# A change to a kernel

A Trainium2 kernel in Tile. Each change is traced through the code before it is run; then its result is given, and at the end why.

## The inputs

From the reference program:

~~~python
D_MODEL = 1024
BATCH = 1
SEQ = 1024
DEPTH = 1
GRID_W = 64
CTX_LEN = 256
RMS_EPS = 1e-6
SHORT_CONV = 3
D_HYENA = 512
HYENA_ORDER = 2
HYENA_EMB_BANDS = 16
HYENA_EMB_DIM = 1 + 2 * HYENA_EMB_BANDS
HYENA_FILTER_HIDDEN = 64
HYENA_DECAY_TARGET = 1e-2
HYENA_MIN_DECAY = math.log(HYENA_DECAY_TARGET) / 1.5
HYENA_MAX_DECAY = math.log(HYENA_DECAY_TARGET) / 0.3
MLSTM_HEADS = 4
MLSTM_HEAD_DIM = 128
D_MLSTM = MLSTM_HEADS * MLSTM_HEAD_DIM
MLSTM_CHUNK = 128
N_BRANCHES = 2
HY_COLS = (HYENA_ORDER + 1) * D_HYENA
ML_COLS = 4 * D_MLSTM
GATE_COLS = 4 * MLSTM_HEADS
MERGE_COLS = N_BRANCHES * D_MODEL
ML_START = HY_COLS
GATE_START = ML_START + ML_COLS
MERGE_START = GATE_START + GATE_COLS
D_IN_PROJ = MERGE_START + MERGE_COLS
N_EXPERTS = 16
EC_CAPACITY_FACTOR = 2
D_FF_EXPERT = 2 * D_MODEL
kernel_name = 'hybrid_hyena_mlstm_ecmoe_dit_layer'
~~~

The reference program's inputs, by name, type and shape:

~~~text
x: float32 [1, 1024, 1024]
c: float32 [1, 1024]
ctx: float32 [1, 256, 1024]
c_ctx: float32 [1024]
w_ada: float32 [1, 1024, 6144]
b_ada: float32 [1, 6144]
norm_mix_g: float32 [1, 1024]
norm_ffn_g: float32 [1, 1024]
w_in: float32 [1, 1024, 5648]
b_in: float32 [1, 5648]
hy_conv: float32 [1, 3, 1536]
hy_f_w1: float32 [1, 33, 64]
hy_f_b1: float32 [1, 64]
hy_f_w2: float32 [1, 64, 64]
hy_f_b2: float32 [1, 64]
hy_f_w3: float32 [1, 64, 2048]
hy_skip: float32 [1, 2, 512]
ml_conv: float32 [1, 3, 1024]
ml_norm_g: float32 [1, 512]
w_branch_hy: float32 [1, 512, 1024]
w_branch_ml: float32 [1, 512, 1024]
w_out: float32 [1, 1024, 1024]
w_router: float32 [1, 1024, 16]
w_exp1: float32 [1, 16, 1024, 2048]
w_exp3: float32 [1, 16, 1024, 2048]
w_exp2: float32 [1, 16, 2048, 1024]
final_norm_g: float32 [1024]
~~~

## The kernel

This version passes the check below. Parts that the changes do not touch are left out, as marked.

~~~python
import math
from contextlib import ExitStack
import numpy as np
import concourse.bass as bass
import concourse.tile as tile
from concourse import mybir
from concourse._compat import with_exitstack
F32 = mybir.dt.float32
F32R = mybir.dt.float32r
I32 = mybir.dt.int32
U32 = mybir.dt.uint32
BF16 = mybir.dt.bfloat16
AF = mybir.ActivationFunctionType
OP = mybir.AluOpType
AX = mybir.AxisListType
PSUM = bass.MemoryType.PSUM
DRAM = bass.MemoryType.DRAM
D = 1024
L = 1024
LC = 256
DH = 512
NE = 16
CAP = 128
DFF = 2048
EPS = 1e-6
MAGIC = 12582912.0
TWO_PI_A = 6.28125
TWO_PI_B = 2.0 * math.pi - 6.28125
QSCALE = 128.0 ** -0.5
NEG = -(2.0 ** 60)
C_ID = 0
C_MF = 128
C_MB = 256
C_DF = 384
C_DB = 394
C_SEL = 404
C_SELT = 408
C_END = 448
def constants():
    f8 = np.float64
    order = np.concatenate([np.arange(0, L, 2), np.arange(1, L, 2)])
    t = np.linspace(0.0, 1.0, L, dtype=np.float32)[:, None]
    bands = np.linspace(1e-4, 15, 16, dtype=np.float32)[None, :]
    ang = (np.float32(2.0 * math.pi / L) * np.arange(L, dtype=np.float32)[:, None]) * bands
    z = np.concatenate([t, np.cos(ang), np.sin(ang)], axis=-1).astype(np.float32)
    zT = np.ascontiguousarray(z[order].T)
    deltas = np.abs(np.linspace(math.log(1e-2) / 1.5, math.log(1e-2) / 0.3, DH, dtype=np.float32))
    dec = np.exp(-t.astype(f8) * deltas.astype(f8)[None, :]).astype(np.float32)[order]
    ms = np.concatenate([np.arange(0, 512, 2), np.arange(1, 512, 2)])
    w = np.pi * np.outer(order.astype(f8), 2 * ms.astype(f8) + 1) / 2048.0
    ftab = np.stack([np.cos(w), np.sin(w)]).astype(np.float32)
    th = np.pi * np.outer(2 * ms.astype(f8) + 1, 2 * ms.astype(f8) + 1) / 4096.0
    pq = np.stack([np.cos(th) + np.sin(th), np.cos(th) - np.sin(th)]).astype(np.float32)
    cst = np.zeros((128, C_END), np.float32)
    cst[:, C_ID:C_ID + 128] = np.eye(128)
    s_, t_ = np.meshgrid(np.arange(128), np.arange(128), indexing="ij")
    cst[:, C_MF:C_MF + 128] = np.where(s_ <= t_, 0.0, NEG)
    cst[:, C_MB:C_MB + 128] = np.where(s_ >= t_, 0.0, NEG)
    fo = list(range(10))
    bo = [1, 0] + list(range(9, 1, -1))
    for p in range(40):
        cst[p, C_DF + fo.index(p // 4)] = 1.0
        cst[p, C_DB + bo.index(p // 4)] = 1.0
        cst[p, C_SEL + p % 4] = 1.0
        cst[p % 4, C_SELT + p] = 1.0
    return {"zT": zT, "dec": dec, "ftab": ftab, "pq": pq, "cst": cst}
@with_exitstack
def layer_kernel(ctx: ExitStack, tc: tile.TileContext, A: dict, out: bass.AP, dbg=None, stop=None):
    nc = tc.nc
    V, S, T, G, SY = nc.vector, nc.scalar, nc.tensor, nc.gpsimd, nc.sync
    A = dict(A)
    cp = ctx.enter_context(tc.tile_pool(name="const", bufs=1))
    wk = ctx.enter_context(tc.tile_pool(name="wk", bufs=2))
    pp = ctx.enter_context(tc.tile_pool(name="psum", bufs=8, space=PSUM))
    dr = ctx.enter_context(tc.tile_pool(name="dram", bufs=1, space=DRAM))
    def phase(st, name, side=None):
        pool = st.enter_context(tc.tile_pool(name=name, bufs=1, reuse_waits="tile", side=side))
        def alloc(shape, dt=F32, name=None, tag=None, bufs=1):
            return pool.tile(shape, dt, name=name, tag=tag or name, bufs=bufs)
        return alloc
    def ps(name="ps"):
        return pp.tile([128, 512], F32, name=name, tag="ps")
    def w2(shape, dt=F32, name="w"):
        return wk.tile(shape, dt, name=name, tag="w2", bufs=12)
    def sm(shape, name="sm"):
        return wk.tile(shape, F32, name=name, tag="sm", bufs=16)
    def sub_lo(lo, full, hi):
        V.tensor_tensor(lo, full, hi.bitcast(F32), op=OP.subtract)
    def split(hi, lo, src):
        S.copy(hi, src)
        sub_lo(lo, src, hi)
    def mm3(o, a, b, start, stop):
        T.matmul(o, a[0], b[0], start=start, stop=False)
        T.matmul(o, a[0], b[1], start=False, stop=False)
        T.matmul(o, a[1], b[0], start=False, stop=stop)
    def dump(name, ap):
        if dbg is not None and name in dbg:
            SY.dma_start(dbg[name], ap)
    def bcast_row(ap, n):
        return bass.AP(tensor=ap.tensor, offset=ap.offset, ap=[[0, 128], [1, n]])
    def flat(name):
        a = A[name]
        n = 1
        for s in a.shape:
            n *= s
        return bass.AP(tensor=a.tensor, offset=a.offset, ap=[[1, n]])
    def rows(name, off, n):
        f = flat(name)
        return bass.AP(tensor=f.tensor, offset=f.offset + off, ap=[[128, n], [1, 128]])
    x_d, ctx_d = A["x"][0], A["ctx"][0]
    w_in = A["w_in"][0]
    w_ada = A["w_ada"][0]
    K_d = dr.tile([2, 4, 512, 512], F32, name="K_d")
    eo_d = dr.tile([2, 4, 4, 128, 2, 128], F32, name="eo_d")
    x2c_d = dr.tile([512, 1024], F32, name="x2c_d")
    o_d = dr.tile([512, 1024], F32, name="o_d")
    ga_d = dr.tile([1024, 1024], F32, name="ga_d")
    mb_d = dr.tile([1024, 1024], F32, name="mb_d")
    k_d = dr.tile([10, 128, 4, 128], F32, name="k_d")
    q_d = dr.tile([10, 128, 4, 128], F32, name="q_d")
    v_d = dr.tile([1280, 512], F32, name="v_d")
    xn_d = dr.tile([1024, 1024], F32, name="xn_d")
    acc_d = dr.tile([1024, 1024], F32, name="acc_d")
    cst = cp.tile([128, C_END], F32, name="cst")
    SY.dma_start(cst, A["cst"])
    ident = cst[:, C_ID:C_ID + 128]
    R1 = w2([128, 128], name="R1")
    SY.dma_start(R1[0:48], rows("b_ada", 0, 48))
# ... lines 129 to 139 left out
    colv = cp.tile([128, 192], F32, name="colv")
# ... lines 141 to 145 left out
    def col(i):
        return colv[:, i:i + 1]
    one_t = cp.tile([128, 1], F32, name="one_t")
    V.memset(one_t, 1.0)
    idr = cp.tile([128, 128], F32R, name="idr")
    V.tensor_copy(idr, ident)
    onesr = cp.tile([128, 128], F32R, name="onesr")
    V.memset(onesr.bitcast(F32), 1.0)
    s_pad = cp.tile([128, 8, 32], F32, name="s_pad")
# ... lines 155 to 161 left out
    ada_d = dr.tile([2, 6144], F32, name="ada_d")
    adac = cp.tile([128, 3, 4, 4, 2], F32, name="adac")
# ... lines 164 to 185 left out
    def ada_col(which, r):
        g, q0 = which // 2, 2 * (which % 2)
        return adac[:, g, q0:q0 + 2, :, r]
    filt = {}
    def sine(dst, src, b):
        a = w2([64, 512], name="sn_a")
        V.tensor_scalar(a, src, b, None, op0=OP.add)
        k = w2([64, 512], name="sn_k")
        V.tensor_scalar(k, a, 1.0 / (2.0 * math.pi), MAGIC, op0=OP.mult, op1=OP.add)
        V.tensor_scalar(k, k, -MAGIC, None, op0=OP.add)
        V.scalar_tensor_tensor(a, k, -TWO_PI_A, a, op0=OP.mult, op1=OP.add)
        V.scalar_tensor_tensor(a, k, -TWO_PI_B, a, op0=OP.mult, op1=OP.add)
        V.tensor_scalar(a, a, 3.1415925, -3.1415925, op0=OP.min, op1=OP.max)
        S.activation(dst, a, AF.Sin)
    def filter_mlp(alA, alB):
        zt = alB([33, 1024], name="zt", tag="sset", bufs=8)
        SY.dma_start(zt, A["zT"])
        w1 = w2([33, 64], name="fw1")
        SY.dma_start(w1, A["hy_f_w1"][0])
# ... lines 205 to 207 left out
        for i, n in enumerate(("hy_f_b1", "hy_f_b2")):
            f = flat(n)
            SY.dma_start(bb[:, i:i + 1], bass.AP(tensor=f.tensor, offset=f.offset, ap=[[1, 64], [1, 1]]))
        w3 = [alB([64, 2, 512], name="fw3", tag="sset", bufs=8) for _ in range(2)]
        for o in range(2):
            SY.dma_start(w3[o], A["hy_f_w3"][0][:, o * 1024:(o + 1) * 1024].rearrange("p (d c) -> p d c", d=2))
        skip = alA([128, 2, 512], name="skip")
        SY.dma_start(skip.rearrange("p a b -> p (a b)"), bcast_row(flat("hy_skip"), 1024))
        h1 = alB([64, 1024], name="fh1", tag="sset", bufs=8)
        h2 = alB([64, 1024], name="fh2", tag="sset", bufs=8)
# ... lines 218 to 228 left out
        for o in range(2):
            sd = alB([64, 2, 512], name="w3sd", tag="sset", bufs=8)
            V.tensor_tensor(sd[:, 0, :], w3[o][:, 0, :], w3[o][:, 1, :], op=OP.add)
            V.tensor_tensor(sd[:, 1, :], w3[o][:, 0, :], w3[o][:, 1, :], op=OP.subtract)
            S.copy(whh[0:64, o], sd)
            S.copy(whh[64:128, o], sd)
            sub_lo(wll[:, o], sd, whh[0:64, o])
        S.copy(hl[0:64], h2)
        V.tensor_tensor(hl[64:128], h2, hl[0:64].bitcast(F32), op=OP.subtract)
        for o in range(2):
            p = ps()
            T.matmul(p, h2[:, 0:1].to_broadcast([64, 128]), w3[o][:, 1, :], start=True, stop=True)
            V.tensor_tensor(skip[:, o, :], skip[:, o, :], p, op=OP.subtract)
        S.mul(skip, skip, 1.0 / 2048.0)
        filt.update(hl=hl, whh=whh, wll=wll, skip=skip)
    def filter_tables(kind, al):
        th = []
        for i in range(2):
            hi = al([128, 4, 512], F32R, name=f"fthi{kind}", bufs=2)
            lo = al([128, 4, 512], F32R, name=f"ftlo{kind}", bufs=2)
            for j in range(4):
                raw = w2([128, 512], name="ftraw")
                r0 = (i * 4 + j) * 128
                SY.dma_start(raw, A["ftab"][kind, r0:r0 + 128, :])
                split(hi[:, j], lo[:, j], raw)
                yield
            th.append((hi, lo))
        filt["tab", kind] = th
    def filter_taps(u, al):
        kind, o, hf = u
        sets = [[al([128, 4, 256], F32R, name="fs", tag="sset", bufs=8) for _ in range(2)] for _ in range(2)]
        filt["taps", u] = sets
        hl, whh, wll = filt["hl"], filt["whh"], filt["wll"]
        cs = slice(hf * 256, (hf + 1) * 256)
        for j2 in range(4):
            p = ps()
# ... lines 265 to 269 left out
            f = w2([128, 2, 256], name="fsf")
            js = slice((j2 % 2) * 2, (j2 % 2) * 2 + 2)
            V.tensor_tensor(f, p.rearrange("p (j c) -> p j c", j=2), filt["dec"][j2 // 2][:, js, cs], op=OP.mult)
            hi, lo = sets[j2 // 2]
            split(hi[:, js], lo[:, js], f)
            yield
    def filter_dft(u):
        kind, o, hf = u
        cs = slice(hf * 256, (hf + 1) * 256)
        sets = filt["taps", u]
        r = 1.0 / 2048.0
        for mp in range(2):
# ... lines 282 to 303 left out
            for i in range(2):
                V.scalar_tensor_tensor(res[i], pv[1], sg[i], tmp, op0=OP.mult, op1=OP.add)
                G.dma_start(K_d[o, kind * 2 + i, mp * 256:(mp + 1) * 256, cs].rearrange("(m p) c -> p m c", p=128), res[i])
    def rsqrt(ss, n, inv):
        v = sm([128, n], name="rq_v")
        V.tensor_scalar(v, ss, inv, EPS, op0=OP.mult, op1=OP.add)
        r = sm([128, n], name="rq_r")
        S.activation(r, v, AF.Sqrt)
        V.reciprocal(r, r)
        V.tensor_tensor(v, v, r, op=OP.mult)
        V.tensor_tensor(v, v, r, op=OP.mult)
        V.tensor_scalar(v, v, -0.5, 1.5, op0=OP.mult, op1=OP.add)
        V.tensor_tensor(r, r, v, op=OP.mult)
        return r
    def rms_scale(xt, junk):
        ss = sm([128, 1], name="ss")
        S.activation(junk, xt, AF.Square, accum_out=ss)
        return rsqrt(ss, 1, 1.0 / D)
    def run(*gens):
        gens = [list(g) for g in gens]
        while gens:
            for g in list(gens):
                for _ in range(g[1]):
                    try:
                        next(g[0])
                    except StopIteration:
                        gens.remove(g)
                        break
# ... lines 332 to 337 left out
    filter_mlp(alA, alB)
    filt["dec"] = [alA([128, 4, 512], name="dec", bufs=2) for _ in range(2)]
    for i in range(2):
        SY.dma_start(filt["dec"][i], A["dec"][i * 512:(i + 1) * 512].rearrange("(j p) c -> p j c", p=128))
    ag0 = ada_group(0, lambda k: alada([128, 2048], name="wada", bufs=3))
    run((filter_tables(0, alC), 1))
# ... lines 344 to 355 left out
    AB = cp.tile([128, 2, 2, 8], F32, name="AB")
# ... lines 357 to 360 left out
    al1 = phase(sx1, "hx1", side="right")
    def normed_T(src, t0, n_tiles, r, hi_of, lo_of):
        n = n_tiles * 128
        xs = []
        for i in range(n_tiles):
            xt = al1([128, 1024], name="xt", bufs=4)
            SY.dma_start(xt, src[t0 + i * 128:t0 + (i + 1) * 128, :])
            xs.append(xt)
        for xt in xs:
            rs = rms_scale(xt, w2([128, 1024], BF16, name="junk"))
            V.tensor_scalar(xt, xt, rs, None, op0=OP.mult)
            yield
        for k in range(8):
            p = ps()
            for i, xt in enumerate(xs):
                T.transpose(p[:, i * 128:(i + 1) * 128], xt[:, k * 128:(k + 1) * 128], ident)
            hi, lo = hi_of(k), lo_of(k)
            S.activation(hi, p[:, 0:n], AF.Identity, scale=AB[:, r, 0, k:k + 1], bias=AB[:, r, 1, k:k + 1])
            f = w2([128, 512], name="hxf")
            V.tensor_scalar(f[:, 0:n], p[:, 0:n], AB[:, r, 0, k:k + 1], AB[:, r, 1, k:k + 1],
# ... lines 381 to 388 left out
    def hx_gen(th):
        return normed_T(x_d, th * 512, 4, 0, lambda k: hxt[th, 0, k // 4][:, k % 4], lambda k: hxt[th, 1, k // 4][:, k % 4])
# ... lines 391 to 406 left out
    def hx(k, o, n):
        th, o = o // 512, o % 512
        return hxt[th, 0, k // 4][:, k % 4, o:o + n], hxt[th, 1, k // 4][:, k % 4, o:o + n]
    p2 = ExitStack()
    al = phase(p2, "proj")
    def w4(shape, dt=F32, name="w4"):
        return al(shape, dt, name=name, tag="w4", bufs=4)
    def load_w(segs):
        n = sum(s[1] for s in segs)
        hi, lo = [], []
        for kh in range(2):
            raw = al([128, 4, 264], name="wraw", bufs=2)
            o = 0
            for c0, m in segs:
                SY.dma_start(raw[:, :, o:o + m], w_in[kh * 512:(kh + 1) * 512, c0:c0 + m].rearrange("(k p) n -> p k n", p=128))
                o += m
            h = al([128, 4, 264], F32R, name="whi", bufs=4)
            l = al([128, 4, 264], F32R, name="wlo", bufs=4)
            split(h[:, :, 0:n], l[:, :, 0:n], raw[:, :, 0:n])
            hi.append(h)
            lo.append(l)
        return hi, lo
    def proj_fm(w, j, dst, bias, n_tok, src, start=0):
        hi, lo = w
        for t0 in range(start, start + n_tok, 512):
            n = min(512, start + n_tok - t0)
            p = ps()
            for k in range(8):
                a = hi[k // 4][:, k % 4, j * 128:(j + 1) * 128], lo[k // 4][:, k % 4, j * 128:(j + 1) * 128]
                mm3(p[:, 0:n], a, src(k, t0, n), k == 0, k == 7)
            S.activation(dst[:, t0:t0 + n], p[:, 0:n], AF.Identity, bias=bias)
    def hcs(k, o, n):
        return hc[0][:, k, o:o + n], hc[1][:, k, o:o + n]
    def conv(dst, src, w3c, n_tok, rl):
        V.tensor_scalar(dst, src, w3c[1], None, op0=OP.mult)
        dv = dst.rearrange("p (r l) -> p r l", l=rl)
        sv = src.rearrange("p (r l) -> p r l", l=rl)
        V.scalar_tensor_tensor(dv[:, :, 1:], sv[:, :, :rl - 1], w3c[0], dv[:, :, 1:], op0=OP.mult, op1=OP.add)
        V.scalar_tensor_tensor(dv[:, :, :rl - 1], sv[:, :, 1:], w3c[2], dv[:, :, :rl - 1], op0=OP.mult, op1=OP.add)
    def mcv(j):
        return [col(c_mcv + i * 8 + j) for i in range(3)]
    def hcv(j):
        return [col(c_hcv + i * 12 + j) for i in range(3)]
    def to_chunks(dst_d, c0, j, cv, n_tok):
        G.dma_start(dst_d[c0:c0 + n_tok // 128, :, j, :].rearrange("c p t -> p c t"),
                    cv[:, 0:n_tok].rearrange("p (c t) -> p c t", t=128))
# ... lines 453 to 455 left out
    vbias = w4([128, 528], name="vbias")
    f = flat("b_in")
    SY.dma_start(vbias[:, 0:512], bcast_row(bass.AP(tensor=f.tensor, offset=f.offset + 2560, ap=[[1, 512]]), 512))
    SY.dma_start(vbias[:, 512:528], bcast_row(bass.AP(tensor=f.tensor, offset=f.offset + 3584, ap=[[1, 16]]), 16))
    blocks = ([[(2560, 264)], [(2824, 248), (3584, 16)]]
              + [[(c, 256)] for c in (2048, 2304, 1536, 1792, 0, 256, 512, 768, 1024, 1280, 3072, 3328)]
              + [[(3600 + 256 * b, 256)] for b in range(8)])
    loaded = []
    def block(b):
        while len(loaded) < min(b + 2, len(blocks)):
            loaded.append(load_w(blocks[len(loaded)]))
        return loaded[b]
    def v_tiles():
# ... lines 469 to 485 left out
    def qk_tiles():
        for j in range(8):
            w = block(2 + j // 2)
            isk = j < 4
            for (n_tok, src, rl, c0) in (((256, hcs, 256, 0), (1024, hx, 64, 2)) if isk else ((1024, hx, 64, 2),)):
                pb = w4([128, 1024], name="pb")
                proj_fm(w, j % 2, pb, col(c_bin + (16 + j if isk else 8 + j)), n_tok, src)
                cv = w4([128, 1024], name="cv")
                conv(cv[:, 0:n_tok], pb[:, 0:n_tok], mcv(4 + j if isk else j - 4), n_tok, rl)
                S.activation(cv[:, 0:n_tok], cv[:, 0:n_tok], AF.Silu)
                to_chunks(k_d if isk else q_d, c0, j % 4, cv, n_tok)
            yield
    hs = [al1([128, 2, 512], name="hs", tag="xt", bufs=4) for _ in range(4)]
    def hsv(c):
        return hs[c // 2][:, c % 2, :].rearrange("p (h e) -> p h e", h=4)
    gate = {}
    def ml_gates():
# ... lines 503 to 511 left out
        for dr_ in range(2):
# ... lines 513 to 523 left out
            M = alm([40, 128], name=f"M{dr_}")
# ... lines 525 to 606 left out
    v4 = lambda t: t.rearrange("p (h e) -> p h e", h=4)
    def ml_step(dr_, c, last):
        cols, gHL, mHL, pHL = gate[dr_]
        dl = selr[:, 4 * c:4 * c + 4].unsqueeze(2).to_broadcast([104, 4, 128])
# ... lines 611 to 684 left out
    def mlstm():
        fo = list(range(10))
        bo = [1, 0] + list(range(9, 1, -1))
        for i in range(10):
            for dr_, c in ((0, fo[i]), (1, bo[i])):
                yield from ml_step(dr_, c, i == 9)
    def proj_half(w, j, t0, bias):
        hi, lo = w
        p = ps()
        for k in range(8):
            a = hi[k // 4][:, k % 4, j * 128:(j + 1) * 128], lo[k // 4][:, k % 4, j * 128:(j + 1) * 128]
            mm3(p, a, hx(k, t0, 512), k == 0, k == 7)
        t = w2([128, 512], name="sg")
        S.activation(t, p, AF.Sigmoid, bias=bias)
        return t
# ... lines 700 to 728 left out
                def post(eo=eo, part=j // 4, jc=j % 4):
                    for x_ in range(2):
                        p = ps()
                        ev = eo[:, x_].rearrange("p r i -> p (r i)")
                        for tt in range(4):
                            T.transpose(p[:, tt * 128:(tt + 1) * 128], ev[:, tt * 128:(tt + 1) * 128], ident)
                        st = w2([128, 4, 128], name="eost")
                        S.copy(st.rearrange("p a b -> p (a b)"), p)
                        G.dma_start(eo_d[part, jc, :, :, x_, :].rearrange("t p c -> p t c"), st)
# ... lines 738 to 740 left out
    def interleave(ga, gb, na, nb):
        done = 0
        for i in range(nb):
            next(gb)
            while done < na and done * nb < (i + 1) * na:
                next(ga)
                done += 1
    def ada_rest():
        for g in (1, 2):
            for _ in ada_group(g, lambda k: al1([128, 2048], name="wada", tag=("hch", "hcl")[k % 2])):
                yield
# ... lines 752 to 757 left out
    def rest_tile():
        next(rs_)
        yield
        next(rs_)
        yield
        next(rs_, None)
        next(ar, None)
        yield
    yb = {}
    def head_norm():
        hss = sm([128, 32], name="hss")
        for c in range(8):
# ... lines 770 to 772 left out
            if c % 4 == 3:
                yield
        hrs = rsqrt(hss, 32, 1.0 / 128)
        for c in range(8):
            v = hsv(c)
# ... lines 778 to 780 left out
        for n in range(2):
            for h in range(4):
# ... lines 783 to 790 left out
                else:
                    t = w4([128, 2, 512], F32R, name="yb1")
                    hi, lo = t[:, 0], t[:, 1]
                split(hi, lo, ot)
                yb[n, h] = hi, lo
                if h % 2 == 1:
                    yield
    ml = mlstm()
    for _ in range(20):
        for _ in rest_tile():
            next(ml)
    if dbg is not None and "hs" in dbg:
        for i in range(4):
            SY.dma_start(dbg["hs"][:, 2 * i:2 * i + 2], hs[i])
# ... lines 805 to 817 left out
    def load_wml(b):
        raw = al([128, 4, 264], name="wraw", bufs=2)
        SY.dma_start(raw[:, :, 0:256], A["w_branch_ml"][0][:, b * 256:(b + 1) * 256].rearrange("(k p) n -> p k n", p=128))
        hi, lo = alw([128, 4, 256], F32R, name="wmh", bufs=2), alw([128, 4, 256], F32R, name="wml", bufs=2)
        split(hi, lo, raw[:, :, 0:256])
        wml.append((hi, lo))
    def ml_branch():
        for dt_, n in ([(d_, n) for d_ in range(4) for n in range(2)]
                       + [(d_, 0) for d_ in range(4, 8)] + [(d_, 1) for d_ in range(4, 8)]):
            b, o = dt_ // 2, (dt_ % 2) * 128
            w = block(18 + b)
            while len(wml) < min(b + 2, 4):
                load_wml(len(wml))
            sg = proj_half(w, dt_ % 2, n * 512, col(c_bmg + 8 + dt_))
            p = ps()
# ... lines 833 to 837 left out
    def pair(t):
        return t.rearrange("p (x c) -> p x c", x=2)
    def hyena_data(cg):
        De = al1([128, 2, 2, 2, 128], F32R, name="De", tag="xt", bufs=4)
        Do = al1([128, 2, 2, 4, 128], F32R, name="Do", tag=("hch", "hcl")[cg % 2])
        return (De[:, 0], De[:, 1]), (Do[:, 0], Do[:, 1])
    def hyena_fill(De, Do, tt, src):
        if tt < 2:
            split(De[0][:, tt], De[1][:, tt], src)
        else:
            split(Do[0][:, tt - 2, 0:3:2], Do[1][:, tt - 2, 0:3:2], src)
            for d_ in Do:
                G.tensor_scalar(d_[:, tt - 2, 3:0:-2], d_[:, tt - 2, 0:3:2].bitcast(F32), -1.0, None, op0=OP.mult)
    hdat = {}
    def load_eo(cg):
        D_ = hyena_data(cg)
        for i in range(2):
            eo = w2([128, 2, 2, 128], name="heo")
            SY.dma_start(eo.rearrange("p t x c -> p t (x c)"), eo_d[0, cg, 2 * i:2 * i + 2].rearrange("t p x c -> p t (x c)"))
            for t in range(2):
                hyena_fill(*D_, 2 * i + t, eo[:, t])
        hdat[cg] = D_
    def load_xe(cg):
        xe = al1([128, 4, 2, 128], name="hxe", tag="xt", bufs=4)
        SY.dma_start(xe.rearrange("p t x c -> p t (x c)"), eo_d[1, cg].rearrange("t p x c -> p t (x c)"))
        hdat[cg, "x"] = xe
    pqh, pql = [], []
    def hyena_pre():
        for i in range(2):
            pqh.append(al1([128, 4, 512], F32R, name="pqh", tag="hx00", bufs=2))
            pql.append(al1([128, 4, 512], F32R, name="pql", tag="hx01", bufs=2))
        load_eo(0)
        for m in range(4):
            ms_ = slice(m * 128, (m + 1) * 128)
            for i in range(2):
                raw = w2([128, 4, 128], name="pqraw")
                SY.dma_start(raw, A["pq"][i][:, ms_].rearrange("(j p) m -> p j m", p=128))
                split(pqh[i][:, :, ms_], pql[i][:, :, ms_], raw)
            yield
            if m == 1:
# ... lines 878 to 887 left out
    if stop == "mlstm":
        sx1.close()
        return
    late = phase(ctx, "late")
    pz, p3 = ExitStack(), ExitStack()
    alz = phase(pz, "z")
    zs = [alz([128, 2, 1024], F32R, name=f"z{i}") for i in range(4)]
    al = phase(p3, "hyena")
    def tab(which, odd, row, c0, c1):
        i = which ^ odd
        return pqh[i][:, row, c0:c1], pql[i][:, row, c0:c1]
    def hyena_group(cg):
        cs = slice(cg * 128, (cg + 1) * 128)
        De, Do = hdat[cg]
        for o in range(2):
            Yh = [al([128, 6, 128], F32R, name="Yh", bufs=8) for _ in range(4)]
            Yl = [al([128, 6, 128], F32R, name="Yl", bufs=8) for _ in range(4)]
            for mt in range(4):
                Kt = w2([128, 4, 128], name="Kt")
# ... lines 907 to 922 left out
                G.tensor_tensor(t1[:, 0], t1[:, 0], t2[:, 1], op=OP.add)
                V.tensor_tensor(t1[:, 1], t1[:, 1], t2[:, 0], op=OP.subtract)
                for y in (1, 0):
                    split(Yh[mt][:, 3 * y:3 * y + 2], Yl[mt][:, 3 * y:3 * y + 2], t1[:, y, ::-1])
                S.mul(Yh[mt][:, 2::3], Yh[mt][:, 0:4:3].bitcast(F32), -1.0)
                G.tensor_scalar(Yl[mt][:, 2::3], Yl[mt][:, 0:4:3].bitcast(F32), -1.0, None, op0=OP.mult)
            if o == 1:
                x2t = al([128, 1024], name="x2t", bufs=2)
                SY.dma_start(x2t, x2c_d[cs, :])
            yield
# ... lines 933 to 955 left out
            else:
                pE, pO = ps("hyE"), ps("hyO")
                for mt in range(4):
                    odd = mt // 2
                    Y = lambda s_: (Yh[mt][:, s_], Yl[mt][:, s_])
# ... lines 961 to 968 left out
                S.copy(es, pE)
                for n, op in ((0, OP.add), (1, OP.subtract)):
                    s2 = w2([128, 2, 256], name="s2")
                    V.tensor_tensor(s2.rearrange("p r i -> p (r i)"), es, pO, op=op)
                    zt = w2([128, 512], name="zt")
                    zv, xv = (zt[:, :], x2t[:, 0:512]) if n == 0 else (zt[:, ::-1], x2t[:, 1023:511:-1])
                    V.tensor_tensor(zv.rearrange("p (i r) -> p r i", r=2), s2, xv.rearrange("p (i r) -> p r i", r=2), op=OP.mult)
                    split(zs[cg][:, 0, n * 512:(n + 1) * 512], zs[cg][:, 1, n * 512:(n + 1) * 512], zt)
            yield
    hg = [hyena_group(g) for g in range(4)]
# ... lines 979 to 987 left out
    def gate_row(row, which, q_):
        f = flat("b_ada")
        q_.dma_start(row, bcast_row(bass.AP(tensor=f.tensor, offset=f.offset + which * 1024, ap=[[1, 1024]]), 1024))
        for q in range(2):
            t = w2([128, 512], name="growt")
            c0 = which * 1024 + q * 512
            q_.dma_start(t, bcast_row(ada_d[0, c0:c0 + 512], 512))
            V.tensor_tensor(row[:, q * 512:(q + 1) * 512], row[:, q * 512:(q + 1) * 512], t, op=OP.add)
        return row
    grow2 = gate_row(late([128, 1024], name="grow2"), 2, SY)
    AB2 = late([128, 2, 8], F32, name="AB2")
    V.scalar_tensor_tensor(AB2[:, 0, :].rearrange("p (q j) -> p q j", q=2), ada_col(4, 0), 1.0,
                           colv[:, c_gff:c_gff + 8].rearrange("p (q j) -> p q j", q=2), op0=OP.add, op1=OP.mult)
    V.tensor_copy(AB2[:, 1, :].rearrange("p (q j) -> p q j", q=2), ada_col(3, 0))
    wr = w2([128, 8, 16], name="wr")
    SY.dma_start(wr, A["w_router"][0].rearrange("(k p) e -> p k e", p=128))
    wrs = late([128, 8, 16], F32, name="wrs")
    V.tensor_tensor(wrs, wr, AB2[:, 0, :].unsqueeze(2).to_broadcast([128, 8, 16]), op=OP.mult)
    rb = late([128, 16], F32, name="rb")
    p = ps()
    for k in range(8):
# ... lines 1009 to 1012 left out
    wbt = [al1([128, 2, 1024], F32R, name="wb01", tag=t) for t in ("hch", "hcl")]
    wbx = [al1([128, 1024], F32R, name="wb23", tag="xt", bufs=4) for _ in range(4)]
    wb = [(wbt[0][:, i], wbt[1][:, i]) for i in range(2)] + [(wbx[i], wbx[2 + i]) for i in range(2)]
    for ct in range(4):
        for q in range(2):
            raw = w2([128, 512], name="wbr")
            qs = slice(q * 512, (q + 1) * 512)
            SY.dma_start(raw, A["w_branch_hy"][0][ct * 128:(ct + 1) * 128, qs])
            split(wb[ct][0][:, qs], wb[ct][1][:, qs], raw)
    next(hg[2])
    next(hg[3])
    p3.close()
    if dbg is not None and "ya" in dbg:
        for ct in range(4):
            for n in range(2):
# ... lines 1028 to 1037 left out
    woA = [[al1([128, 4, 512], F32R, name="woA", tag=f"hx0{v}", bufs=2) for _ in range(2)] for v in range(2)]
    def load_wo(k, dst, c0):
        raw = w2([128, 512], name="wor")
        SY.dma_start(raw, A["w_out"][0][k * 128:(k + 1) * 128, c0:c0 + 512])
        split(dst[0], dst[1], raw)
    jobs = [(d_, n) for n in range(2) for d_ in range(8)]
    gates = []
    def gate_tiles(i):
        while len(gates) < min(i + 3, 16):
            d_, n = jobs[len(gates)]
            t = []
            for src in (ga_d, mb_d):
                a = w2([128, 512], name="gab")
                SY.dma_start(a, src[d_ * 128:(d_ + 1) * 128, n * 512:(n + 1) * 512])
                t.append(a)
            gates.append(t)
        return gates[i]
    def hy_mm(p, i, ct):
        d_, n = jobs[i]
        ds, ns = slice(d_ * 128, (d_ + 1) * 128), slice(n * 512, (n + 1) * 512)
        mm3(p, (wb[ct][0][:, ds], wb[ct][1][:, ds]), (zs[ct][:, 0, ns], zs[ct][:, 1, ns]), ct == 0, ct == 3)
    def hy_out(p, i):
        d_, n = jobs[i]
        ga, gb = gate_tiles(i)
        V.tensor_tensor(ga, p, ga, op=OP.mult)
        G.tensor_tensor(ga, ga, gb, op=OP.add)
        split(mg[n][0][:, d_], mg[n][1][:, d_], ga)
        k = i // 2
        if i % 2 == 1:
            load_wo(k, (woA[0][k // 4][:, k % 4], woA[1][k // 4][:, k % 4]), 0)
# ... lines 1068 to 1081 left out
    pxs = ExitStack()
    al = phase(pxs, "xs")
    woB = ([al1([128, 4, 512], F32R, name="woB", tag=t) for t in ("hch", "hcl")],
           [al1([128, 2, 512], F32R, name="woB", tag="xt", bufs=4) for _ in range(4)])
    def wo(v, k, m):
        if m == 0:
            return woA[v][k // 4][:, k % 4]
        return woB[0][v][:, k] if k < 4 else woB[1][2 * v + (k - 4) // 2][:, k % 2]
    xs = []
    for tt in range(8):
        xt = al([128, 1024], name="xs", bufs=8)
        SY.dma_start(xt, x_d[tt * 128:(tt + 1) * 128, :])
        xs.append(xt)
    def wo_tile(tt, m):
        n, ts_ = tt // 4, slice((tt % 4) * 128, (tt % 4 + 1) * 128)
        p = ps()
        for k in range(8):
            mm3(p, (mg[n][0][:, k, ts_], mg[n][1][:, k, ts_]), (wo(0, k, m), wo(1, k, m)), k == 0, k == 7)
        ms_ = slice(m * 512, (m + 1) * 512)
        y = w2([128, 512], name="y")
        V.tensor_tensor(y, p, grow2[:, ms_], op=OP.mult)
        (V if m else G).tensor_tensor(xs[tt][:, ms_], xs[tt][:, ms_], y, op=OP.add)
    afp = late([128, 4, 48], name="afp")
    G.memset(afp, 0.0)
    lgh = late([128, 8, 16], F32, name="lgh")
    lg = late([128, 8, 16], F32, name="lg")
    ssq = late([128, 2, 8], F32, name="ssq")
    xTs = {}
    def fin_T(tt, q):
        xq = xs[tt][:, q * 512:(q + 1) * 512]
        G.dma_start(acc_d[tt * 128:(tt + 1) * 128, q * 512:(q + 1) * 512], xq)
        S.activation(w2([128, 512], BF16, name="junk"), xq, AF.Square, accum_out=ssq[:, q, tt:tt + 1])
        p = ps()
        for k in range(4):
            T.transpose(p[:, k * 128:(k + 1) * 128], xq[:, k * 128:(k + 1) * 128], ident)
        t = w2([128, 4, 128], name="xT")
        V.tensor_copy(t, p.rearrange("p (k c) -> p k c", k=4))
        xTs[tt, q] = t
    def fin_L(tt, q):
        if q == 1:
            ss = sm([128, 1], name="ss")
            V.tensor_tensor(ss, ssq[:, 0, tt:tt + 1], ssq[:, 1, tt:tt + 1], op=OP.add)
            rs = rsqrt(ss, 1, 1.0 / D)
        pl = ps("pl")
        for k in range(4):
# ... lines 1127 to 1130 left out
        V.tensor_tensor(lg[:, tt, :], pl[:, 0:16], lgh[:, tt, :], op=OP.add)
        V.scalar_tensor_tensor(lg[:, tt, :], lg[:, tt, :], rs, rb, op0=OP.mult, op1=OP.add)
        for h in range(2):
            xn = al([128, 512], name="xn", bufs=3) if tt < 7 else w2([128, 512], name="xn")
            xq = xs[tt][:, h * 512:(h + 1) * 512]
            if tt < 7:
                S.activation(xn, xq, AF.Identity, scale=rs)
            else:
                G.tensor_scalar(xn, xq, rs, None, op0=OP.mult)
            G.dma_start(xn_d[tt * 128:(tt + 1) * 128, h * 512:(h + 1) * 512], xn)
    for q in range(2):
        for tt in range(8):
# ... lines 1143 to 1158 left out
    S.activation(sm([128, 1], name="warm"), one_t, AF.Exp)
    pxs.close()
    pmg.close()
    sx1.close()
    dump("x2", acc_d)
    if dbg is not None and "lg" in dbg:
        SY.dma_start(dbg["lg"], lg)
    if stop == "router":
        return
    mx = w2([128, 8], name="mx")
    V.tensor_reduce(mx, lg, axis=AX.X, op=OP.max)
    ex = w2([128, 8, 16], name="ex")
    V.tensor_tensor(ex, lg, mx.unsqueeze(2).to_broadcast([128, 8, 16]), op=OP.subtract)
    S.activation(ex, ex, AF.Exp)
    sx = w2([128, 8], name="sx")
    V.tensor_reduce(sx, ex, axis=AX.X, op=OP.add)
    rc = w2([128, 8], name="rc")
    V.reciprocal(rc, sx)
    for hf in range(2):
        V.tensor_tensor(afp[:, :, 32 * hf:32 * hf + 16], ex[:, 4 * hf:4 * hf + 4, :],
                        rc[:, 4 * hf:4 * hf + 4].unsqueeze(2).to_broadcast([128, 4, 16]), op=OP.mult)
    p = ps()
    for i in range(4):
        T.transpose(p[0:48, i * 128:(i + 1) * 128], afp[:, i, :], ident)
    aw = w2([48, 512], name="aw")
    vals = late([48, 128], F32, name="vals")
    idxu = late([48, 128], U32, name="idxu")
    for r in range(16):
        cur = aw if r else p[0:48, :]
        V.max(vals[:, r * 8:(r + 1) * 8], cur)
        V.max_index(idxu[:, r * 8:(r + 1) * 8], vals[:, r * 8:(r + 1) * 8], cur)
        if r < 15:
            V.match_replace(aw, vals[:, r * 8:(r + 1) * 8], cur, -1.0)
    idxf = w2([48, 128], name="idxf")
    V.tensor_copy(idxf, idxu)
    bv = w2([16, 2, 128], name="bv")
    V.tensor_copy(bv[:, 0, :], vals[32:48, ::-1])
    V.tensor_scalar(bv[:, 1, :], idxf[32:48, ::-1], 512.0, None, op0=OP.add)
    selm = w2([16, 128], name="selm")
    V.tensor_tensor(selm, vals[0:16], bv[:, 0, :], op=OP.is_ge)
    mrg = w2([16, 2, 128], name="mrg")
    V.tensor_tensor(mrg[:, 0, :], vals[0:16], bv[:, 0, :], op=OP.max)
    dfi = w2([16, 128], name="dfi")
    V.tensor_tensor(dfi, idxf[0:16], bv[:, 1, :], op=OP.subtract)
    V.tensor_tensor(dfi, dfi, selm, op=OP.mult)
    V.tensor_tensor(mrg[:, 1, :], dfi, bv[:, 1, :], op=OP.add)
    p = ps()
    for i in range(2):
        T.transpose(p[:, i * 16:(i + 1) * 16], mrg[:, i, :], ident[0:16, 0:16])
    gatec = late([128, 16], F32, name="gatec")
    V.tensor_copy(gatec, p[:, 0:16])
    idxc = late([128, 16], I32, name="idxc")
    V.tensor_copy(idxc, p[:, 16:32])
    dump("gatec", gatec)
    dump("idxc", idxc)
    if stop == "topk":
        return
    p5 = ExitStack()
    al = phase(p5, "moe", side="right")
    w1d, w3d, w2d = A["w_exp1"][0], A["w_exp3"][0], A["w_exp2"][0]
    RAW, PAIR = 14, 5
    ring = {}
    def slot(name, i, n, shape, dt=F32):
        t = ring.pop((name, i), None)
        return al(shape, dt, name=name, tag=f"{name}{i % n}") if t is None else t
    def raw_tile(i):
        return slot("er", i, RAW, [128, 4, 512])
    def pair_tiles(i):
        return slot("eh", i, PAIR, [128, 2, 512], F32R), slot("el", i, PAIR, [128, 2, 512], F32R)
    def place(t, *key):
        ring[key] = t
    def place_raw(*ii):
        for i in ii:
            place(raw_tile(i), "er", i)
    def place_pair(*ii):
        for i in ii:
            for t, v in zip(pair_tiles(i), ("eh", "el")):
                place(t, v, i)
    place(al([128, 1024], name="xg"), "xg")
    place(al([128, 8, 128], F32R, name="xgh"), "xgh")
    place(al([128, 8, 128], F32R, name="xgl"), "xgl")
    place(al([128, 1024], name="ye"), "ye")
    place_raw(*range(6, 9))
    place_pair(0, 1, 2, 3)
    place_pair(*range(4, PAIR))
    place_raw(*range(9, RAW))
    place_raw(4, 5)
    place_raw(0, 1, 2, 3)
    def one(name, shape, dt=F32):
        t = ring.pop((name,), None)
        return al(shape, dt, name=name) if t is None else t
    steps = [(e, fq) for e in range(NE) for fq in range(4)]
    slabs = []
    for i in range(len(steps) + 1):
        if i < len(steps):
            e, fq = steps[i]
            fs = slice(fq * 512, (fq + 1) * 512)
            for wd in (w1d, w3d):
                for kh in range(2):
                    slabs.append(wd[e, kh * 512:(kh + 1) * 512, fs])
        if i > 0:
            e, fq = steps[i - 1]
            for n in range(2):
                slabs.append(w2d[e, fq * 512:(fq + 1) * 512, n * 512:(n + 1) * 512])
    raws, pairs = [], []
    taken = [0]
    def fill(n):
        while True:
            while len(raws) < min(len(pairs) // 2 + RAW, len(slabs)):
                raw = raw_tile(len(raws))
                SY.dma_start(raw, slabs[len(raws)].rearrange("(k p) n -> p k n", p=128))
                raws.append(raw)
            i = len(pairs)
            if i >= min(n + PAIR, 2 * len(slabs)):
                return
            hi, lo = pair_tiles(i)
            raw = raws[i // 2][:, 2 * (i % 2):2 * (i % 2) + 2]
            S.copy(hi, raw)
            (G if i < 6 or i % 6 == 5 else V).tensor_tensor(lo, raw, hi.bitcast(F32), op=OP.subtract)
            pairs.append((hi, lo))
    def take():
        n = taken[0]
        taken[0] += 1
        fill(n)
        return pairs[n]
    def gather(e):
        xg = one("xg", [128, 1024])
        G.indirect_dma_start(out=xg, out_offset=None, in_=xn_d,
                             in_offset=bass.IndirectOffsetOnAxis(ap=idxc[:, e:e + 1], axis=0))
        return xg
    def gather_T(xg):
        gh, gl = one("xgh", [128, 8, 128], F32R), one("xgl", [128, 8, 128], F32R)
        for n in range(2):
            p = ps()
            for k in range(4):
                T.transpose(p[:, k * 128:(k + 1) * 128], xg[:, (n * 4 + k) * 128:(n * 4 + k + 1) * 128], ident)
            f = w2([128, 4, 128], name="xgf")
            ks = slice(n * 4, n * 4 + 4)
            V.tensor_tensor(f, p.rearrange("p (k c) -> p k c", k=4),
                            AB2[:, 0, ks].unsqueeze(2).to_broadcast([128, 4, 128]), op=OP.mult)
            V.tensor_tensor(f, f, AB2[:, 1, ks].unsqueeze(2).to_broadcast([128, 4, 128]), op=OP.add)
            split(gh[:, ks], gl[:, ks], f)
        return gh, gl
    def up(x):
        p = ps("pup")
        for kh in range(4):
            hi, lo = take()
            for k in range(2):
                kk = kh * 2 + k
                mm3(p, (x[0][:, kk], x[1][:, kk]), (hi[:, k], lo[:, k]), kk == 0, kk == 7)
        return p
    def act_T(g):
        p = ps()
        for k in range(4):
            T.transpose(p[:, k * 128:(k + 1) * 128], g[:, k * 128:(k + 1) * 128], ident)
        hi, lo = w2([128, 4, 128], F32R, name="gh"), w2([128, 4, 128], F32R, name="gl")
        split(hi, lo, p.rearrange("p (k c) -> p k c", k=4))
        return hi, lo
    def down(fq, gt, acc):
        for n in range(2):
            for kh in range(2):
                wh, wl = take()
                for j in range(2):
                    k = kh * 2 + j
                    mm3(acc[n], (gt[0][:, k], gt[1][:, k]), (wh[:, j], wl[:, j]), fq == 0 and k == 0, fq == 3 and k == 3)
    def finish(e, acc):
        ye = one("ye", [128, 1024])
        for n in range(2):
            ns = slice(n * 512, (n + 1) * 512)
            V.scalar_tensor_tensor(ye[:, ns], acc[n], gatec[:, e:e + 1], grow5[:, ns], op0=OP.mult, op1=OP.mult)
        G.indirect_dma_start(out=acc_d, out_offset=bass.IndirectOffsetOnAxis(ap=idxc[:, e:e + 1], axis=0),
                             in_=ye, in_offset=None, compute_op=OP.add)
    fill(0)
    xg = gather(0)
    xs = {0: gather_T(xg)}
    grow5 = gate_row(late([128, 1024], name="grow5", tag="grow2"), 5, G)
    g_prev = None
    acc = None
    for i in range(len(steps) + 1):
        if i < len(steps):
            e, fq = steps[i]
            if fq == 1 and e + 1 < NE:
                xg = gather(e + 1)
            pa = up(xs[e])
        if g_prev is not None:
            gt = act_T(g_prev)
        if i < len(steps):
            pb = up(xs[e])
            if fq == 3 and e + 1 < NE:
                xs[e + 1] = gather_T(xg)
        if g_prev is not None:
            pe_, pf = steps[i - 1]
            if pf == 0:
                acc = [ps("acc0"), ps("acc1")]
            down(pf, gt, acc)
            if pf == 3:
                finish(pe_, acc)
        if i < len(steps):
            s = w2([128, 512], name="sil")
            S.activation(s, pa, AF.Silu)
            g_prev = w2([128, 512], name="gg")
            V.tensor_tensor(g_prev, s, pb, op=OP.mult)
    gfin = late([128, 1024], name="gfin", tag="grow2")
    SY.dma_start(gfin, bcast_row(flat("final_norm_g"), 1024))
    for tt in range(8):
        xt = al([128, 1024], name="xf", tag=f"er{tt % RAW}")
        SY.dma_start(xt, acc_d[tt * 128:(tt + 1) * 128, :])
        rs = rms_scale(xt, al([128, 1024], name="junk", tag=f"eh{tt % 3}"))
        V.scalar_tensor_tensor(xt, xt, rs, gfin, op0=OP.mult, op1=OP.mult)
        SY.dma_start(out[0, tt * 128:(tt + 1) * 128, :], xt)
    p5.close()
_INS = ["x", "c", "ctx", "c_ctx", "w_ada", "b_ada", "norm_mix_g", "norm_ffn_g", "w_in", "b_in", "hy_conv",
        "hy_f_w1", "hy_f_b1", "hy_f_w2", "hy_f_b2", "hy_f_w3", "hy_skip", "ml_conv", "ml_norm_g", "w_branch_hy",
        "w_branch_ml", "w_out", "w_router", "w_exp1", "w_exp3", "w_exp2", "final_norm_g"]
def kernel(**inputs):
    import concourse.bacc as _bacc
    from concourse.bass_utils import run_bass_kernel_spmd as _run
    nc = _bacc.Bacc("TRN2", target_bir_lowering=False, num_devices=1)
    arrays, aps = {}, {}
    given = {n: np.ascontiguousarray(inputs[n]) for n in _INS}
    given.update(constants())
    for name, a in given.items():
        arrays[f"in_{name}_dram"] = a
        aps[name] = nc.dram_tensor(f"in_{name}_dram", a.shape, mybir.dt.from_np(a.dtype), kind="ExternalInput").ap()
    out = nc.dram_tensor("out_0_dram", (1, L, D), F32, kind="ExternalOutput").ap()
    with tile.TileContext(nc) as tc:
        layer_kernel(tc, aps, out)
    r = _run(nc, [arrays], core_ids=[0])
    return r.results[0]["out_0_dram"]
~~~

## The check

Each version is built for the chip and then run in the instruction-level simulator with its race detector on. The run must end, and the outputs must be finite and agree with the reference within bounds. A version can fail by a data race, a semaphore race, a deadlock, NaN or inf, wrong values, a read of memory that it has not written, or a refusal by the build. The simulator fills memory that was never written with NaN and refuses most reads of bytes that still belong to an earlier tile. Tile gives a tile its slot at its first write; tiles of one tag take their slots in the order in which the code first writes them, while other ready work may be reordered; a deadlock over slots is found when the kernel is built.

## Change 1, to the kernel above

~~~diff
--- before.py
+++ after.py
@@ -63,7 +63,8 @@
         cst[p, C_DB + bo.index(p // 4)] = 1.0
         cst[p, C_SEL + p % 4] = 1.0
         cst[p % 4, C_SELT + p] = 1.0
-    return {"zT": zT, "dec": dec, "ftab": ftab, "pq": pq, "cst": cst}
+    tok = np.arange(L, dtype=np.float32)
+    return {"tok": tok, "zT": zT, "dec": dec, "ftab": ftab, "pq": pq, "cst": cst}
 @with_exitstack
 def layer_kernel(ctx: ExitStack, tc: tile.TileContext, A: dict, out: bass.AP, dbg=None, stop=None):
     nc = tc.nc
@@ -1209,6 +1210,8 @@
     V.tensor_copy(gatec, p[:, 0:16])
     idxc = late([128, 16], I32, name="idxc")
     V.tensor_copy(idxc, p[:, 16:32])
+    idxl = late([128, 1], F32, name="idxl")
+    V.tensor_copy(idxl, p[:, 31:32])
     dump("gatec", gatec)
     dump("idxc", idxc)
     if stop == "topk":
@@ -1274,7 +1277,7 @@
             hi, lo = pair_tiles(i)
             raw = raws[i // 2][:, 2 * (i % 2):2 * (i % 2) + 2]
             S.copy(hi, raw)
-            (G if i < 6 or i % 6 == 5 else V).tensor_tensor(lo, raw, hi.bitcast(F32), op=OP.subtract)
+            (G if i < 6 or (i % 6 == 5 and i < 2 * len(slabs) - 12) else V).tensor_tensor(lo, raw, hi.bitcast(F32), op=OP.subtract)
             pairs.append((hi, lo))
     def take():
         n = taken[0]
@@ -1321,11 +1324,12 @@
                 for j in range(2):
                     k = kh * 2 + j
                     mm3(acc[n], (gt[0][:, k], gt[1][:, k]), (wh[:, j], wl[:, j]), fq == 0 and k == 0, fq == 3 and k == 3)
+    def scaled(e, acc, n, dst):
+        V.scalar_tensor_tensor(dst, acc[n], gatec[:, e:e + 1], grow5[:, n * 512:(n + 1) * 512], op0=OP.mult, op1=OP.mult)
     def finish(e, acc):
         ye = one("ye", [128, 1024])
         for n in range(2):
-            ns = slice(n * 512, (n + 1) * 512)
-            V.scalar_tensor_tensor(ye[:, ns], acc[n], gatec[:, e:e + 1], grow5[:, ns], op0=OP.mult, op1=OP.mult)
+            scaled(e, acc, n, ye[:, n * 512:(n + 1) * 512])
         G.indirect_dma_start(out=acc_d, out_offset=bass.IndirectOffsetOnAxis(ap=idxc[:, e:e + 1], axis=0),
                              in_=ye, in_offset=None, compute_op=OP.add)
     fill(0)
@@ -1351,21 +1355,56 @@
             if pf == 0:
                 acc = [ps("acc0"), ps("acc1")]
             down(pf, gt, acc)
-            if pf == 3:
+            if pf == 3 and pe_ < NE - 1:
                 finish(pe_, acc)
         if i < len(steps):
             s = w2([128, 512], name="sil")
             S.activation(s, pa, AF.Silu)
             g_prev = w2([128, 512], name="gg")
             V.tensor_tensor(g_prev, s, pb, op=OP.mult)
-    gfin = late([128, 1024], name="gfin", tag="grow2")
-    SY.dma_start(gfin, bcast_row(flat("final_norm_g"), 1024))
+    n_raw = [len(raws)]
+    def spare(shape, dt=F32, name=None):
+        n_raw[0] += 1
+        return al(shape, dt, name=name, tag=f"er{(n_raw[0] - 1) % RAW}")
+    tg = spare([128, 2, 1024], name="tg")
+    SY.dma_start(tg[:, 0], bcast_row(A["tok"], 1024))
+    xf = []
+    for i in range(4):
+        t = spare([128, 2, 1024], name="xf")
+        for j in range(2):
+            tt = 2 * i + j
+            SY.dma_start(t[:, j], acc_d[tt * 128:(tt + 1) * 128, :])
+            xf.append(t[:, j])
+        if i == 0:
+            SY.dma_start(tg[:, 1], bcast_row(flat("final_norm_g"), 1024))
+    hot = spare([128, 1024], F32R, name="hot")
+    G.tensor_scalar(hot, tg[:, 0], idxl, None, op0=OP.is_equal)
+    yhl = spare([128, 2, 2, 512], F32R, name="yhl")
+    for n in range(2):
+        t = w2([128, 512], name="yel")
+        scaled(NE - 1, acc, n, t)
+        split(yhl[:, 0, n], yhl[:, 1, n], t)
+    sq = spare([128, 8, 2], name="sq")
+    def last(t0):
+        rs = rsqrt(sq[:, t0:t0 + 2, 0], 2, 1.0 / D)
+        for i in range(2):
+            xt = xf[t0 + i]
+            if i == 0:
+                V.scalar_tensor_tensor(xt, xt, rs[:, i:i + 1], tg[:, 1], op0=OP.mult, op1=OP.mult)
+            else:
+                S.activation(xt, xt, AF.Identity, scale=rs[:, i:i + 1])
+                G.tensor_tensor(xt, xt, tg[:, 1], op=OP.mult)
+            SY.dma_start(out[0, (t0 + i) * 128:(t0 + i + 1) * 128, :], xt)
     for tt in range(8):
-        xt = al([128, 1024], name="xf", tag=f"er{tt % RAW}")
-        SY.dma_start(xt, acc_d[tt * 128:(tt + 1) * 128, :])
-        rs = rms_scale(xt, al([128, 1024], name="junk", tag=f"eh{tt % 3}"))
-        V.scalar_tensor_tensor(xt, xt, rs, gfin, op0=OP.mult, op1=OP.mult)
-        SY.dma_start(out[0, tt * 128:(tt + 1) * 128, :], xt)
+        for n in range(2):
+            p = ps()
+            for v in range(2):
+                T.matmul(p, hot[:, tt * 128:(tt + 1) * 128], yhl[:, v, n], start=(v == 0), stop=(v == 1))
+            V.tensor_tensor(xf[tt][:, n * 512:(n + 1) * 512], p, xf[tt][:, n * 512:(n + 1) * 512], op=OP.add)
+        S.activation(w2([128, 1024], BF16, name="junk"), xf[tt], AF.Square, accum_out=sq[:, tt, 0:1])
+        if tt % 2 == 1 and tt > 1:
+            last(tt - 3)
+    last(6)
     p5.close()
 _INS = ["x", "c", "ctx", "c_ctx", "w_ada", "b_ada", "norm_mix_g", "norm_ffn_g", "w_in", "b_in", "hy_conv",
         "hy_f_w1", "hy_f_b1", "hy_f_w2", "hy_f_b2", "hy_f_w3", "hy_skip", "ml_conv", "ml_norm_g", "w_branch_hy",
~~~

### Trace

1. The diff, in order.
 - `constants()`: adds `tok`, float32 [1024], values 0..1023.
 - After `idxc`: `idxl`, late pool, [128,1] F32, copied from `p[:, 31:32]` in PSUM.
 - `fill`: the engine choice for `lo`; from i = 756 the i % 6 == 5 cases go to V instead of G.
 - `scaled` is factored out of `finish`; `finish` is called only for experts 0..14.
 - Tail: `gfin` is removed. `spare` tiles on tags `er*` hold `tg`, four `xf`, `hot`, `yhl` and `sq`. A one-hot matmul adds expert 15 to the rows in SBUF, and `last` then normalizes and stores them.

2. Does `idxl` hold the indices of expert 15? The transposes write `p[:, i*16:(i+1)*16]` for i = 0, 1, so columns 16..31 hold `mrg[:, 1, :]`, one per expert, and column 31 is e = 15. `idxc` takes `p[:, 16:32]`, so `idxc[:, 15]` and `idxl` come from the same cell. The copy sits before any reuse of that PSUM tile, and V may read PSUM. The value is an integer below 1024, built from `idxf` and +512, which is exact in fp32. It is written before its only reader, `hot`.

3. Token numbering. `afp[:, :, 32*hf...]` takes `ex[:, 4*hf:4*hf+4]`, and position i*128+c in half hf is token hf*512 + i*128 + c. That is the row order in which `xn_d` and `acc_d` are written (`tt * 128`). `tok[t] = t` is therefore the same numbering.

4. `tok` reaches the chip through `given.update(constants())` and `nc.dram_tensor(...).ap()`. `bcast_row` uses `ap.tensor` and `ap.offset` with `[[0,128],[1,1024]]`, so all 1024 elements exist and all of `tg[:, 0]` is filled.

5. `fill` engine switch. 2*len(slabs): 64 steps give 4 slabs each and 2 down slabs each, so 384 slabs and 768 pairs; the bound is 756. Pairs 761 and 767 move to V. All operands are SBUF, and V already does the same operation for other i. Only the engine differs.

6. `spare` slots. The last take is n = 767, and `fill(767)` has filled all 384 raws, so `n_raw` starts at 384. 384 % 14 = 6. Tags: `tg` er6; `xf` er7, er8, er9, er10; `hot` er11; `yhl` er12; `sq` er13. Bytes per partition: an `er` slot is 4*512*4 = 8192; `tg` and `xf` are 2*1024*4 = 8192; `yhl` is 2*2*512*4 = 8192; `hot` is 4096; `sq` is 64. None enlarges a tag.

7. Could those slots still hold slabs? The last occupants are raws 370..377 for er6..er13. Raw 370 is read by pairs 740 and 741, raw 377 by 754 and 755, all emitted before the tail. Each new tile's first write waits for those readers. Could this form a cycle? The readers need pair slots freed by matmuls of earlier pairs, and none of those depends on `tg`, `xf` or `hot`. Slabs 378..383 sit in er0..er5, which the tail never takes. Even an early `xf` load on the SY queue would wait only for `finish(14)` and for raws already loaded. No cycle.

8. Ordering of `acc_d`. `finish(14)` scatters with add at i = 60. The eight `SY.dma_start(t[:, j], acc_d[...])` are later in program order and read a tracked DRAM tile, so each waits for the scatter's completion semaphore, as the Trainium skill's DMA page requires of a DMA that reads what an earlier one wrote. Expert 15 never writes `acc_d`, so no write follows these reads.

9. `acc` lifetime. `acc` is allocated at i = 61 (pf 0 of expert 15), and down runs with pf = 0..3 at i = 61..64. At i = 64 `finish` is skipped, and the name still holds the two tiles when `scaled(NE - 1, acc, n, t)` runs. First pair (fq 0, k 0) start, last (fq 3, k 3) stop: complete sums. PSUM tiles born in between are pa, p, pb at i = 62 and 63 and p at 64, each consumed without waiting for the tail. Do the 16 tail tiles block? They come after `scaled` in program order, and each is freed by its own V add. Eight slots suffice.

10. `scaled` for n = 0 and 1: V reads one PSUM input, the scalar `gatec[:, 15:16]` and `grow5` in SBUF, and writes w2 `t` [128,512]. `grow5` still owns tag `grow2`, because `gfin` no longer replaces it. `split` then fills `yhl[:, 0, n]` (hi) and `yhl[:, 1, n]` (lo); all four blocks are written.

11. `hot`: G compares `tg[:, 0]` with the [128,1] F32 scalar, everything in SBUF, with F32R output. The value is 1.0 or 0.0. GpSimd is barred from PSUM, and none is used here.

12. Matmul: lhsT `hot[:, tt*128:(tt+1)*128]` is [128 slots, 128 tokens], rhs [128 slots, 512]. By the Trainium skill's TensorE page the result is lhsT.T @ rhs, so row t is the sum over slots whose index is t. v = 0 start, v = 1 stop: hi + lo. 512 fp32 is one bank, and each group has its own tile. Both operands are F32R, produced as F32R. Trip tt = 0 adds into `xf[0]`, columns 0..511 then 512..1023; a middle trip tt = 3 uses tokens 384..511, loaded from rows 384..511; tt = 7 uses 896..1023. This equals what the scatter would have added. The row reads happen after the 15 other experts, and addition order is unchanged: expert 15 is last.

13. `sq`: `accum_out=sq[:, tt, 0:1]` writes plane 0 only. Does any read touch plane 1? `sq[:, t0:t0+2, 0]` is a stride-2 read of two written values; plane 1 is never read. `last` calls: tt = 3 gives last(0), tt = 5 last(2), tt = 7 last(4), then last(6). Rows 0..7 are each finished once, and each needs `sq` of t0 and t0+1, written by then.

14. `rsqrt(..., 2, 1/D)` makes [128,2] tiles, within the `sm` tag, which also has a [128,32] tile. `junk` is BF16 [128,1024], 2048 B, within a w2 slot; it is discarded, while the accumulator is F32.

15. Normalization. For i = 0: xt * rs * g on V. For i = 1: S scales by rs, then G multiplies by `tg[:, 1]`. `tg[:, 1]` is written by the SY load of `final_norm_g` before either. In-place use keeps identical in and out patterns. The S to G to DMA chain is dependent accesses to one tile, so Tile places the waits. The output DMA reads xt last.

16. Space. The only new permanent tile is `idxl`, 4 B, padded to 32 B per partition. Printed tiles: moe 114688 + 40960 + 16384 = 172032; w2 24576; sm 2048; printed consts about 5152; late about 7744 without `idxl`: 211552 of about 212,800. Part of the kernel is left out, so the total cannot be formed; growth is 32 B and nothing else grows.

17. Weighing. No ordering, slot or numeric fault was found. The riskiest new access is the `xf` load of `acc_d` with expert 15 supplied separately; it is closed by the tracked write of `finish(14)` and by `if pf == 3 and pe_ < NE - 1`. The remaining doubt is the 32 B. The forecast is that the version passes.

Verdict before the run: it passes the check (chance of passing: 90 in 100).

### Result

The version passed the check.

## Why change 1 passed

A near version deadlocked:

~~~text
DeadlockException: Deadlock detected!
Tile junk_21105 (needed by I-21106, InstActivation from kernel.py::1404) is waiting for a slot of tag 'er6' of pool 'moe' (bufs=1); all of that tag's slots are held by tg_20982.
If the tiles on a line above must be live at the same time, raise bufs= for their tag or give some of them another tag.
  line 1423, in kernel: with tile.TileContext(nc) as tc:
~~~

From that version to this one:

~~~diff
--- before.py
+++ after.py
@@ -1402,5 +1402,5 @@
                 T.matmul(p, hot[:, tt * 128:(tt + 1) * 128], yhl[:, v, n], start=(v == 0), stop=(v == 1))
             V.tensor_tensor(xf[tt][:, n * 512:(n + 1) * 512], p, xf[tt][:, n * 512:(n + 1) * 512], op=OP.add)
-        S.activation(spare([128, 1024], name="junk"), xf[tt], AF.Square, accum_out=sq[:, tt, 0:1])
+        S.activation(w2([128, 1024], BF16, name="junk"), xf[tt], AF.Square, accum_out=sq[:, tt, 0:1])
         if tt % 2 == 1 and tt > 1:
             last(tt - 3)
~~~

The tail could most easily have broken in the slots of the scratch tile `junk`. The line that keeps it right is `S.activation(w2([128, 1024], BF16, name="junk"), ...)`. Its tile comes from the w2 ring of 12 slots, and each `junk` is written once and read by nothing, so its slot frees at once.

The near version took `junk` from `spare`, which walks the 14 `er` tags with bufs=1. The counter starts at 384: `tg` gets er6, the four `xf` er7 to er10, `hot` er11, `yhl` er12 and `sq` er13. The eight `junk` tiles would then be numbers 392 to 399. Those for tt = 0 to 5 take er0 to er5. The one for tt = 6 is number 398, and 398 % 14 = 6, the tag of `tg`.

`tg[:, 1]` is still needed by `last(4)` and `last(6)`. `last(6)` needs `sq` for tt = 6, which that very activation writes. The activation waits for `tg`, and `tg` waits for the activation. The message names this wait: `junk_21105`, tag 'er6', held by `tg_20982`. That it is the tt = 6 tile follows from the count.

The rule is that a one-slot tag passes on only after its holder's last access. The message and the code give it. The build stopped, so no program existed.

On a chip. No chip run of this version is shown, and a pass in the simulator leaves that open.

The trace in hindsight. Steps 6 and 7 decided it: they place `tg` to `sq` on er6 to er13 and show that the old slabs there drain. The pairs 761 and 767 of step 5, and i = 60 to 64 in steps 8 and 9 recount correctly. Step 14 puts `junk` in w2 with the right size, but does not ask how long `tg` must live, nor what one more `spare` tile per trip would do; the ring wrap that broke the near version stayed unexamined. Step 16 rested partly on left-out lines; the result settles that space doubt.

To carry over. When a tail reuses a ring of one-slot tags, number every tile taken, loop trips included, and check that none wraps onto a tag whose holder is read later by work that depends on the new tile.
